# Eviction order in the hand-ordered section that joins the output projection to the FFN up-projection pipeline

A Trainium2 kernel in Tile, reviewed for correctness before it was run.

## The reference

~~~python
import jax, jax.numpy as jnp
from jax import lax
import numpy as np
D_MODEL = 1024
BATCH = 1
SEQ = 1024
DEPTH = 1
HEAD_DIM = 64
W_FOX = (D_MODEL * 3 // 8) // HEAD_DIM * HEAD_DIM
N_HEADS_FOX = W_FOX // HEAD_DIM
CONV_CH = D_MODEL // 4
W_DIL = D_MODEL - W_FOX - CONV_CH
N_HEADS_DIL = W_DIL // HEAD_DIM
DILATION_PAIRS = ((128, 1), (512, 4), (2048, 16))
CONV_K = 31
FFN_CONV_K = 3
D_FF = ((8 * D_MODEL // 3 + 127) // 128) * 128
Q_BLOCK = 128
EPS = 1e-6
OFF_QA = 0
OFF_KA = OFF_QA + W_FOX
OFF_VA = OFF_KA + W_FOX
OFF_FA = OFF_VA + W_FOX
OFF_QB = OFF_FA + N_HEADS_FOX
OFF_KB = OFF_QB + W_DIL
OFF_VB = OFF_KB + W_DIL
OFF_GV = OFF_VB + W_DIL
OFF_GG = OFF_GV + CONV_CH
N_IN = OFF_GG + CONV_CH
kernel_name = 'hybrid_fox_dilated_conformer_convffn'
def rmsnorm(x, g):
    xf = x.astype(jnp.float32)
    y = xf * lax.rsqrt(jnp.mean(xf * xf, axis=-1, keepdims=True) + EPS)
    return (y * g.astype(jnp.float32)).astype(x.dtype)
def layernorm(x, g, b):
    xf = x.astype(jnp.float32)
    mu = jnp.mean(xf, axis=-1, keepdims=True)
    xc = xf - mu
    y = xc * lax.rsqrt(jnp.mean(xc * xc, axis=-1, keepdims=True) + EPS)
    return (y * g.astype(jnp.float32) + b.astype(jnp.float32)).astype(x.dtype)
def causal_dwconv(x, w, b):
    k, c = w.shape
    y = lax.conv_general_dilated(x, w[:, None, :].astype(x.dtype), window_strides=(1,),
                                 padding=[(k - 1, 0)], dimension_numbers=('NWC', 'WIO', 'NWC'),
                                 feature_group_count=c)
    return y + b.astype(x.dtype)
def forgetting_attention(q, k, v, log_f):
    B, S, H, Dh = q.shape
    nb = S // Q_BLOCK
    c = jnp.cumsum(log_f, axis=1)
    c_k = jnp.transpose(c, (0, 2, 1))[:, :, None, :]
    qb = q.reshape(B, nb, Q_BLOCK, H, Dh).swapaxes(0, 1)
    cb = c.reshape(B, nb, Q_BLOCK, H).swapaxes(0, 1)
    kpos = jnp.arange(S)
    scale = Dh ** -0.5
    def block(args):
        qi, ci, i = args
        s = jnp.einsum('bqhd,bkhd->bhqk', qi, k, preferred_element_type=jnp.float32) * scale
        s = s + jnp.transpose(ci, (0, 2, 1))[..., None] - c_k
        qpos = i * Q_BLOCK + jnp.arange(Q_BLOCK)
        s = jnp.where(kpos[None, :] <= qpos[:, None], s, -jnp.inf)
        p = jax.nn.softmax(s, axis=-1)
        return jnp.einsum('bhqk,bkhd->bqhd', p.astype(v.dtype), v)
    o = lax.map(block, (qb, cb, jnp.arange(nb)))
    return o.swapaxes(0, 1).reshape(B, S, H, Dh)
def dilated_branch(q, k, v, window, dilation):
    B, S, H, Dh = q.shape
    blk = window // dilation
    span = blk * dilation
    sp = -(-S // span) * span
    nb = sp // span
    pad = ((0, 0), (0, sp - S), (0, 0), (0, 0))
    def strided(t):
        return jnp.pad(t, pad).reshape(B, nb, blk, dilation, H, Dh)
    qs, ks, vs = strided(q), strided(k), strided(v)
    def with_prev(t):
        prev = jnp.concatenate([jnp.zeros_like(t[:, :1]), t[:, :-1]], axis=1)
        return jnp.concatenate([prev, t], axis=2)
    kc, vc = with_prev(ks), with_prev(vs)
    s = jnp.einsum('bnqrhd,bnkrhd->bnrhqk', qs, kc, preferred_element_type=jnp.float32) * (Dh ** -0.5)
    qi = blk + jnp.arange(blk)
    ki = jnp.arange(2 * blk)
    delta = qi[:, None] - ki[None, :]
    band = (delta >= 0) & (delta <= blk)
    first = (jnp.arange(nb) == 0)[:, None, None] & (ki < blk)[None, None, :]
    valid = band[None] & ~first
    s = jnp.where(valid[None, :, None, None], s, -jnp.inf)
    m = jnp.max(s, axis=-1, keepdims=True)
    e = jnp.exp(s - m)
    l = jnp.sum(e, axis=-1)
    num = jnp.einsum('bnrhqk,bnkrhd->bnqrhd', e.astype(v.dtype), vc,
                     preferred_element_type=jnp.float32)
    num = num.reshape(B, sp, H, Dh)[:, :S]
    def to_seq(t):
        return jnp.transpose(t, (0, 1, 4, 2, 3)).reshape(B, sp, H)[:, :S]
    return num, to_seq(m[..., 0]), to_seq(l)
def dilated_mixture(q, k, v):
    parts = [dilated_branch(q, k, v, w, d) for (w, d) in DILATION_PAIRS]
    m_all = parts[0][1]
    for _, m, _ in parts[1:]:
        m_all = jnp.maximum(m_all, m)
    num = 0.0
    den = 0.0
    for n_p, m_p, l_p in parts:
        a = jnp.exp(m_p - m_all)
        num = num + a[..., None] * n_p
        den = den + a * l_p
    return (num / den[..., None]).astype(q.dtype)
def setup_inputs(seed: int = 0) -> dict:
    key = jax.random.key(seed)
    ks = jax.random.split(key, 20)
    f32 = jnp.float32
    def nrm(k, shape, scale):
        return jax.random.normal(k, shape, f32) * scale
    return {
        'x': nrm(ks[0], (BATCH, SEQ, D_MODEL), 1.0),
        'ln1_g': 1.0 + nrm(ks[1], (DEPTH, D_MODEL), 0.02),
        'w_in': nrm(ks[2], (DEPTH, D_MODEL, N_IN), D_MODEL ** -0.5),
        'b_forget': jax.random.uniform(ks[3], (DEPTH, N_HEADS_FOX), f32, 1.0, 4.0),
        'g_out_fox': 1.0 + nrm(ks[4], (DEPTH, W_FOX), 0.02),
        'g_out_dil': 1.0 + nrm(ks[5], (DEPTH, W_DIL), 0.02),
        'conv_w': nrm(ks[6], (DEPTH, CONV_K, CONV_CH), CONV_K ** -0.5),
        'conv_b': nrm(ks[7], (DEPTH, CONV_CH), 0.02),
        'cnorm_g': 1.0 + nrm(ks[8], (DEPTH, CONV_CH), 0.02),
        'cnorm_b': nrm(ks[9], (DEPTH, CONV_CH), 0.02),
        'w_o': nrm(ks[10], (DEPTH, D_MODEL, D_MODEL), D_MODEL ** -0.5),
        'ln2_g': 1.0 + nrm(ks[11], (DEPTH, D_MODEL), 0.02),
        'w_up': nrm(ks[12], (DEPTH, D_MODEL, 2 * D_FF), D_MODEL ** -0.5),
        'ffn_conv_w': nrm(ks[13], (DEPTH, FFN_CONV_K, 2 * D_FF), FFN_CONV_K ** -0.5),
        'ffn_conv_b': nrm(ks[14], (DEPTH, 2 * D_FF), 0.02),
        'w_down': nrm(ks[15], (DEPTH, D_FF, D_MODEL), D_FF ** -0.5),
        'g_final': 1.0 + nrm(ks[16], (D_MODEL,), 0.02),
    }
def reference(x, ln1_g, w_in, b_forget, g_out_fox, g_out_dil, conv_w, conv_b, cnorm_g, cnorm_b,
              w_o, ln2_g, w_up, ffn_conv_w, ffn_conv_b, w_down, g_final):
    B, S, _ = x.shape
    for l in range(DEPTH):
        h = rmsnorm(x, ln1_g[l])
        p = jnp.einsum('bsd,dn->bsn', h, w_in[l])
        qa = p[..., OFF_QA:OFF_KA].reshape(B, S, N_HEADS_FOX, HEAD_DIM)
        ka = p[..., OFF_KA:OFF_VA].reshape(B, S, N_HEADS_FOX, HEAD_DIM)
        va = p[..., OFF_VA:OFF_FA].reshape(B, S, N_HEADS_FOX, HEAD_DIM)
        log_f = jax.nn.log_sigmoid(p[..., OFF_FA:OFF_QB].astype(jnp.float32)
                                   + b_forget[l].astype(jnp.float32))
        ya = forgetting_attention(qa, ka, va, log_f).reshape(B, S, W_FOX)
        ya = rmsnorm(ya, g_out_fox[l])
        qb = p[..., OFF_QB:OFF_KB].reshape(B, S, N_HEADS_DIL, HEAD_DIM)
        kb = p[..., OFF_KB:OFF_VB].reshape(B, S, N_HEADS_DIL, HEAD_DIM)
        vb = p[..., OFF_VB:OFF_GV].reshape(B, S, N_HEADS_DIL, HEAD_DIM)
        yb = dilated_mixture(qb, kb, vb).reshape(B, S, W_DIL)
        yb = rmsnorm(yb, g_out_dil[l])
        yc = p[..., OFF_GV:OFF_GG] * jax.nn.sigmoid(p[..., OFF_GG:N_IN])
        yc = causal_dwconv(yc, conv_w[l], conv_b[l])
        yc = jax.nn.silu(layernorm(yc, cnorm_g[l], cnorm_b[l]))
        y = jnp.concatenate([ya, yb, yc], axis=-1)
        x = x + jnp.einsum('bsd,de->bse', y, w_o[l])
        h2 = rmsnorm(x, ln2_g[l])
        u = jnp.einsum('bsd,df->bsf', h2, w_up[l])
        u = causal_dwconv(u, ffn_conv_w[l], ffn_conv_b[l])
        hidden = jax.nn.silu(u[..., :D_FF]) * u[..., D_FF:]
        x = x + jnp.einsum('bsf,fd->bsd', hidden, w_down[l])
    return rmsnorm(x, g_final)
_first_inputs = setup_inputs
def setup_inputs(seed=0):
    import zlib
    import numpy as np
    out = dict(_first_inputs(seed))
    spreads = {}
    factors = {'g_out_fox': 5.617,
     'g_out_dil': 5.144,
     'conv_b': 5.781,
     'cnorm_g': 8.0,
     'cnorm_b': 8.0,
     'ln2_g': 4.691,
     'ffn_conv_b': 4.942,
     'g_final': 2.862}
    for name, (base, spread) in spreads.items():
        noise = np.random.default_rng([zlib.crc32(name.encode()), seed]).standard_normal(out[name].shape)
        drawn = base * np.exp(spread * noise) if base else spread * noise
        out[name] = __import__('jax').numpy.asarray(drawn.astype(out[name].dtype))
    for name, factor in factors.items():
        out[name] = (out[name] * factor).astype(out[name].dtype)
    return out
_narrow_inputs = setup_inputs
def setup_inputs(seed=0):
    out = dict(_narrow_inputs(seed))
    wider = {'g_out_fox': 3.61, 'g_out_dil': 3.62, 'cnorm_g': 4.6, 'cnorm_b': 4.33, 'g_final': 3.23}
    for name, times in wider.items():
        mean = out[name].mean()
        out[name] = (mean + times * (out[name] - mean)).astype(out[name].dtype)
    return out
_drawn_inputs = setup_inputs
def setup_inputs(seed=0):
    import zlib
    import numpy as np
    out = dict(_drawn_inputs(seed))
    spreads = {}
    factors = {}
    for name, (base, spread) in spreads.items():
        noise = np.random.default_rng([zlib.crc32(name.encode()), seed]).standard_normal(out[name].shape)
        drawn = base * np.exp(spread * noise) if base else spread * noise
        out[name] = __import__('jax').numpy.asarray(drawn.astype(out[name].dtype))
    for name, factor in factors.items():
        out[name] = (out[name] * factor).astype(out[name].dtype)
    return out
~~~

## The kernel before

This version deadlocked:

~~~text
DeadlockException: Deadlock detected!
Tile d26_6359 (needed by I-6360, InstDMACopy from kernel.py::947) is waiting for a slot of tag 'raw' of pool 'wp' (bufs=2); all of that tag's slots are held by d19_6182, d21_6237.
Tile d27_6381 (needed by I-6382, InstDMACopy from kernel.py::947) is waiting for a slot of tag 'rw2' of pool 'fp' (bufs=5); all of that tag's slots are held by d20_6206, d22_6261, d23_6283, d24_6309, d25_6332.
Tile ur1rb_6230 (needed by I-6255, InstTensorCopy from kernel.py::974) is waiting for a slot of tag 'rb' of pool 'cp' (bufs=1); all of that tag's slots are held by r2b_4792.
If the tiles on a line above must be live at the same time, raise bufs= for their tag or give some of them another tag.
  line 1221, in kernel: with tile.TileContext(nc) as tc:
~~~

Parts that the change does not touch are left out, as marked.

~~~python
from itertools import chain
from contextlib import ExitStack, nullcontext
import concourse.bass as bass
import concourse.tile as tile
from concourse import mybir
from concourse._compat import with_exitstack
F32 = mybir.dt.float32
F32R = mybir.dt.float32r
BF16 = mybir.dt.bfloat16
AF = mybir.ActivationFunctionType
ALU = mybir.AluOpType
PSUM = bass.MemoryType.PSUM
P = 128
S = 1024
D = 1024
DT = D // P
NT = S // P
HALF = 512
NFOX = 6
NPAIR = 3
DFF = 2816
NFF = DFF // P
EPS = 1e-6
BIG = 1e30
WS = (2, 2, 0.6, 2, 0.6, 2, 0.6, 2)
WT = (1.4, 1.0, 1.8, 1.4, 1.4, 1.4, 2.2, 0.2)
TOTAL = sum(WS) + sum((n // 2 + 1) * w for n, w in enumerate(WT))
AHEAD = (3, 1, 1), 2
F1 = (9, 12, 14, 18, 21, 23, 27, 30)
F3 = (2, 4, 6, 14, 1, 6, 10)
FE = (0, 6, 6, 5)
ORD = (1, 6, 7, 5, 4, 2, 3)
UORD = (1, 6, 5, 3, 2, 7, 4)
PARTS = ((0, 1, 2), (3, 4, 5), (6, 7, 8))
NPR = sum(len(g) for g in PARTS)
LAST = 2 * NPR
NL = NFF - LAST
C_LN1, C_LN2, C_GF, C_GFOX, C_GDIL = 0, 8, 16, 24, 27
C_CB, C_CNG, C_CNB, C_CW = 30, 32, 34, 36
C_FW = C_CW + 62
C_FB = C_FW + 3 * 44
C_BF = C_FB + 44
N_PAR = C_BF + NFOX
@with_exitstack
def hybrid_trunk(ctx: ExitStack, tc: tile.TileContext, xT, par, win, wvf, wo, wup, wdn,
                 tri, ident, dtab, outT):
    nc = tc.nc
    V, A, G, T = nc.vector, nc.scalar, nc.gpsimd, nc.tensor
    cp = ctx.enter_context(tc.tile_pool(name="cp", bufs=1))
    wp = ctx.enter_context(tc.tile_pool(name="wp", bufs=4))
    ap_ = ctx.enter_context(tc.tile_pool(name="ap", bufs=16))
    dram = ctx.enter_context(tc.tile_pool(name="dram", bufs=1, space=bass.MemoryType.DRAM))
    A.preload_act_table_set("natural_log_exp_and_others")
    prm = cp.tile([P, N_PAR], F32, name="prm")
    onf = cp.tile([P, P], F32, name="onf")
    V.memset(onf, 1.0)
    epst = cp.tile([P, 1], F32, name="epst")
# ... lines 58 to 62 left out
    def act_tile(name, dt=F32R):
        return ap_.tile([P, S], dt, tag="act", name=name, bufs=16)
    def pair_tile(name, shape=None, dt=F32R):
        return ap_.tile(shape or [P, S], dt, tag="pair", name=name, bufs=8)
    def load_w(src, kt, name, hi_eng=None):
        with tc.high_priority():
            raw = wp.tile([P, 4, P], F32, tag="raw", name=f"raw_{name}", bufs=2)
            nc.sync.dma_start(raw[:, 0:kt, :], src)
            hi = wp.tile([P, 4, P], F32R, tag="wh", name=f"wh_{name}", bufs=3)
            lo = wp.tile([P, 4, P], F32R, tag="wl", name=f"wl_{name}", bufs=3)
# ... lines 73 to 112 left out
    HS = [slice(0, HALF), slice(HALF, S)]
# ... lines 114 to 116 left out
    YORD = (6, 7, 0, 1, 2, 3, 4, 5)
    with ExitStack() as cb_:
        bp = cb_.enter_context(tc.tile_pool(name="bp", bufs=1))
        g1c = bp.tile([P, DT], F32, name="g1c")
        A.dma_start(g1c, par[:, C_LN1:C_LN1 + DT])
        A.dma_start(prm, par)
        idf = bp.tile([P, P], F32, name="idf")
        A.dma_start(idf, ident)
        trf = bp.tile([P, P], F32, tag="tr", name="trf", bufs=1)
        A.dma_start(trf, tri)
        idb = [bp.tile([P, P], BF16, name=f"idb{r}") for r in range(2)]
        mkb = [bp.tile([P, P], BF16, name=f"mkb{r}") for r in range(2)]
        ps1 = cb_.enter_context(tc.tile_pool(name="ps1", bufs=2, space=PSUM))
        def sp_tile(name, shape=None, dt=F32):
            return bp.tile(shape or [P, S], dt, tag="sp", name=name, bufs=6)
        def y_tile(name):
            return bp.tile([P, S], F32, tag="y", name=name, bufs=4)
        def mm_ps(name):
            return ps1.tile([P, HALF], F32, tag="mm", name=name, bufs=2)
        def s_ps(name):
            return ps1.tile([P, HALF], F32, tag="sc", name=name, bufs=5)
        def pt_ps(name):
            return ps1.tile([P, HALF], F32, tag="sc", name=name, bufs=5)
        def half_rsqrt(out, ps, n_mean, name):
            v = bp.tile([P, HALF], F32, tag="ph", name=f"{name}v", bufs=2)
            t = bp.tile([P, HALF], F32, tag="pl", name=f"{name}t", bufs=2)
# ... lines 143 to 145 left out
        acc = bp.tile([P, S], F32, tag="cbA", name="xacc", bufs=1)
# ... lines 147 to 149 left out
        for k in range(DT):
# ... lines 151 to 169 left out
            else:
                if k % 2 == 1:
                    sq = bp.tile([P, 2, S], F32, tag="VS", name=f"sq{k}", bufs=3)
                A.activation(sq[:, k % 2], xr, AF.Square)
                V.tensor_add(acc, acc, sq[:, k % 2])
        r1b = cp.tile([P, S], F32, tag="rb", name="r1b", bufs=1)
# ... lines 176 to 184 left out
        r1c = bp.tile([P, NT], F32, name="r1c")
# ... lines 186 to 230 left out
        fg = bp.tile([P, NT, NFOX], F32, name="fg")
        VS = [bp.tile([P, NT, 4, 64], F32R, tag="VS", name=f"VS{p}", bufs=3) for p in range(NPAIR)]
        gate_mul(0)
        taps = conv_taps(0)
        for t in range(NT):
# ... lines 236 to 242 left out
            vf = bp.tile([P, 390], F32, tag="ev", name=f"vf{t}", bufs=2)
# ... lines 244 to 251 left out
        def proj_q(pr, out):
            QH, QL = pair_tile(f"QH{pr}"), pair_tile(f"QL{pr}")
            out["Q"] = (QH, QL)
            w = load_chunk(win[pr if pr < 3 else pr + 3], 8, f"wq{pr}")
            for i in range(2):
                ps = mm_ps(f"qps{pr}_{i}")
                yield from mm_gen(ps, w, xs, HS[i])
                qs = bp.tile([P, HALF], F32, tag="ev", name=f"qs{pr}_{i}", bufs=2)
# ... lines 260 to 263 left out
        def proj_k(pr, out):
            KH, KL = pair_tile(f"KH{pr}"), pair_tile(f"KL{pr}")
            out["K"] = (KH, KL)
            w = load_chunk(win[pr + 3 if pr < 3 else pr + 6], 8, f"wk{pr}")
            for i in range(2):
                ps = mm_ps(f"kps{pr}_{i}")
                for n, _ in enumerate(mm_gen(ps, w, xs, HS[i])):
                    yield
                    if i == 0 and n == 3:
                        out.pop("late", lambda: None)()
                ks = bp.tile([P, HALF], F32, tag="ev", name=f"ks{pr}_{i}", bufs=2)
                V.tensor_mul(ks, ps, r1b[:, HS[i]])
# ... lines 276 to 278 left out
        def proj_v(pr, out):
            VSp = bp.tile([P, NT, 4, 64], F32R, tag="VS", name=f"VS{pr}", bufs=3)
# ... lines 281 to 291 left out
            for i in range(2):
                ps = mm_ps(f"vtps{pr}_{i}")
                yield from mm_gen(ps, w, xs, HS[i])
                vs = bp.tile([P, HALF], F32, tag="ev", name=f"vs{pr}_{i}", bufs=2)
# ... lines 296 to 298 left out
                vss.append(vs)
            out["late"] = lambda: turn_v(1, vss[1])
        def proj(pr, out):
            yield from proj_q(pr, out)
# ... lines 303 to 307 left out
        def attention(pr, a, bias, fox, y, ahead):
# ... lines 309 to 311 left out
            den = [bp.tile([P, 8], F32, tag="den", name=f"den{pr}_{f}", bufs=3) for f in range(2)]
            def scores(qi):
# ... lines 314 to 319 left out
                for c0 in range(0, nk, HALF):
# ... lines 321 to 323 left out
                    ps = [s_ps(f"s{nm}_{h}") for h in range(2)]
                    diag = fox and c0 + m == nk
                    terms = ((QH, KH), (QL, KH), (QH, KL))
                    for n, (q, k) in enumerate(terms):
                        for h, ro in heads:
                            T.matmul(ps[h][:, 0:m], lhsT=q[ro, qsl], rhs=k[ro, ks],
                                     start=n == 0, stop=n == 2 and not diag)
                    if diag:
                        for r in range(2):
# ... lines 333 to 335 left out
                    for h, _ in heads:
                        m2 = bp.tile([P, 1], F32, tag="mn", name=f"mn{nm}_{h}", bufs=8)
# ... lines 338 to 347 left out
            def sums(f):
# ... lines 349 to 351 left out
                row = bp.tile([8, P], F32, tag="tr", name=f"row{pr}_{f}", bufs=1)
                A.copy(row, tp[0:8, 0:P])
                nc.sync.dma_start(rdd[pr][f], row)
            def divide(i):
                r = bp.tile([P, 256], F32, tag="rdb", name=f"rdb{pr}_{i}", bufs=1)
# ... lines 357 to 360 left out
                yi = y[:, 256 * i:256 * i + 256]
                return lambda: V.tensor_mul(yi, yi, r)
            def turn(i, h, m):
                nm = f"{pr}_{i}_{h}_{m}"
# ... lines 365 to 371 left out
                ph = bp.tile([P, HALF], F32R, tag="ph", name=f"ph{nm}", bufs=2)
                pl = bp.tile([P, HALF], F32R, tag="pl", name=f"pl{nm}", bufs=2)
# ... lines 374 to 387 left out
            for i, h in steps:
                ro = slice(64 * h, 64 * h + 64)
                rx = slice(64 - 64 * h, 128 - 64 * h)
                if i < NT // 2 - 1 and pr >= 2:
                    yield from scores(2 * i + 2 + h)
                av = ps1.tile([P, 256], F32, tag="av", name=f"av{pr}_{i}_{h}", bufs=1)
# ... lines 394 to 398 left out
                for m in range(i + 1):
# ... lines 400 to 405 left out
                    prev = cur
                if i < NT // 2 - 1 and pr < 2:
                    yield from scores(2 * i + 2 + h)
                values(i, h, i, av, prev)
                tmp = bp.tile([P, 256], F32, tag="yt", name=f"yt{pr}_{i}_{h}", bufs=1)
# ... lines 411 to 413 left out
                if (i % 2, h) == (1, 1):
                    todo.pop()()
                    divide(i)()
                    a.get("half", lambda i: None)(i // 2)
        def mix(main, fill, units):
            due = 0.0
# ... lines 420 to 426 left out
        def small(name):
            return bp.tile([P, NT * NFOX], F32, name=name)
# ... lines 429 to 443 left out
        def decay_sums():
# ... lines 445 to 456 left out
            ct = bp.tile([nn, P], F32, name="ct")
            V.tensor_copy(ct, ctp[0:nn, 0:P])
            cd = dram.tile([NT, NFOX, P], F32, name="cd")
            nc.sync.dma_start(cd.rearrange("t h s -> (t h) s"), ct)
            return cd
        def decay(h):
            t = cp.tile([P, S], F32, tag="rb2", name=f"cb{h}", bufs=1) if h % 2 else \
                bp.tile([P, S], F32, tag="cbA", name=f"cb{h}", bufs=1)
# ... lines 465 to 467 left out
        def conv_norm(i):
            q, both = [], []
            def add():
                both.append(bp.tile([P, HALF], F32, tag="ev", name=f"cs{i}", bufs=2))
# ... lines 472 to 478 left out
            def squares():
                for c in range(2):
                    q.append(bp.tile([P, HALF], F32, tag="ph" if c else "pl", name=f"cq{i}{c}", bufs=2))
                    A.activation(q[c], yc[c][:, HS[i]], AF.Square)
                G.tensor_add(q[0], q[0], q[1])
            def scale():
                ps = pt_ps(f"cvar{i}")
                colsum(ps, q[0])
                rb = bp.tile([P, HALF], F32, tag="ev", name=f"crb{i}", bufs=2)
# ... lines 488 to 495 left out
        def group_norm(ys, i, name):
            q = [bp.tile([P, HALF], F32, tag=("pl", "ph")[c % 2], name=f"{name}q{i}{c}", bufs=2)
# ... lines 498 to 504 left out
            rb = bp.tile([P, HALF], F32, tag="ev", name=f"{name}r{i}", bufs=2)
# ... lines 506 to 510 left out
        def split(dst, src, g=None, halves=(0, 1)):
            for i in halves:
                t = ap_.tile([P, 2, HALF], F32R, tag="act", name=f"y{dst}_{i}", bufs=16)
# ... lines 514 to 533 left out
        rdd = [[dram.tile([8, P], F32, name=f"rdd{pr}_{f}") for f in range(2)] for pr in range(6)]
        ycd = [dram.tile([P, S], F32, name=f"ycd{c}") for c in range(2)]
# ... lines 536 to 549 left out
        def fill3():
            acc = cp.tile([P, S], F32, tag="rb2", name="rfacc", bufs=1)
            def squares(c, *hs):
                for h in hs:
                    q = acc[:, h] if c == 0 else bp.tile([P, HALF], F32, tag="ev", name=f"rfq{h.start}{c}", bufs=2)
# ... lines 555 to 557 left out
            def norm(i):
                ps = pt_ps(f"rfps{i}")
                colsum(ps, acc[:, HS[i]])
                rb = bp.tile([P, HALF], F32, tag="ev", name=f"rf{i}", bufs=2)
# ... lines 562 to 564 left out
            a, b = HS
            yield from after(proj_q(4, at[4]), {F3[0]: lambda: squares(0, a, b), F3[1]: lambda: squares(1, a),
                                                F3[2]: lambda: squares(2, a), F3[3]: lambda: norm(0)})
            yield from after(proj_v(4, at[4]), {F3[4]: lambda: squares(1, b), F3[5]: lambda: squares(2, b),
                                                F3[6]: lambda: norm(1)})
            yield from proj_k(4, at[4])
        def last_fill():
            for part in range(2):
                for e in range(DT):
                    yield from out(e, 0, part)
                    if part:
                        acc = r2b_[0][:, HS[0]]
                        q = bp.tile([P, HALF], F32, tag="ev", name=f"xq{e}", bufs=2) if e else acc
# ... lines 578 to 580 left out
                    elif e == 0:
                        r2b_.append(cp.tile([P, S], F32, tag="rb", name="r2b", bufs=1))
# ... lines 583 to 586 left out
        def start(pr):
            fox = pr < 3
            y = cp.tile([P, S], F32, tag="rb2", name="y4", bufs=1) if pr == 4 else y_tile(f"y{pr}")
# ... lines 590 to 592 left out
            else:
                if pr == 3:
                    st["tab"] = bp.tile([P, S], F32, tag="cbA", name="dil_tab", bufs=1)
# ... lines 596 to 635 left out
    fp = ctx.enter_context(tc.tile_pool(name="fp", bufs=1, reuse_waits="tile"))
    ps2 = ctx.enter_context(tc.tile_pool(name="ps2", bufs=8, space=PSUM, reuse_waits="tile"))
    def bank(name):
        return ps2.tile([P, HALF], F32, tag="up", name=name, bufs=8)
    def cb_tile(name, shape=None, dt=F32):
        return fp.tile(shape or [P, 2, HALF], dt, tag="cb", name=name, bufs=12)
    def x_tile(name):
        return fp.tile([P, 2, HALF], F32, tag="x", name=name, bufs=4)
    def ur_tile(name, shape=None):
        return fp.tile(shape or [P, S], F32, tag="ur", name=name, bufs=2)
    ring = []
    START = "RwwwwRw"
    def raw_tile(name, shape=None):
        ring.append(START[len(ring)] if len(ring) < len(START) else ring[-7])
        if ring[-1] == "R":
            return wp.tile(shape or [P, 4, P], F32, tag="raw", name=name, bufs=2)
        return fp.tile(shape or [P, 4, P], F32, tag="rw2", name=name, bufs=5)
    tb = [x_tile(f"tb{k}") for k in range(4)]
    sq2 = ur_tile("sq2", [P, 2, HALF])
    r2vt = cp.tile([P, 2, HALF], F32, tag="rb2", name="r2vt", bufs=1)
    comb = {}
    def half_pair(name, pool, dt=F32):
        if pool == "a":
            return ap_.tile([P, 2, HALF], dt, tag="act", name=name, bufs=16)
# ... lines 660 to 685 left out
    PROD = {1: "b11", 2: "b21", 3: "b22", 4: "t4", 5: "t1", 6: "t2", 7: "t3"}
    FULL = slice(0, HALF)
    wcount = [0]
    def wsplit(j, n, t, nk=4, eng=G):
        with tc.high_priority():
            wcount[0] += 1
            pool, tag, b = (fp, "x", 1) if wcount[0] % 4 == 0 else (wp, "", 3)
            hi = pool.tile([P, 4, P], F32R, tag=f"{tag}wh", name=f"wh{j}_{n}", bufs=b)[:, 0:nk]
            lo = pool.tile([P, 4, P], F32R, tag=f"{tag}wl", name=f"wl{j}_{n}", bufs=b)[:, 0:nk]
# ... lines 695 to 697 left out
    def prod(ps, n, w, x=None, first=True, **kw):
        x = x or [comb[PROD[n], k] for k in range(4)]
        x = [(t[:, 0, :], t[:, 1, :]) for t in x]
        for k in range(len(w)):
            mm3(ps, w[k], x[k], FULL, first and k == 0, k == len(w) - 1, **kw)
    free = {"a": 0, "c": 0}
    place = {(b, k): "c" if b in ("t2", "t3", "t4") else "a" for b in PROD.values() for k in range(4)}
    def slot_tile(name, shape, dt=F32):
        pool = max(free, key=lambda p: free[p])
        assert free[pool] > 0
        free[pool] -= 1
        if pool == "a":
            return ap_.tile(shape, dt, tag="act", name=name, bufs=16), pool
        return cb_tile(name, shape, dt), pool
    td = [dram.tile([P, 7, HALF], F32, tag=f"td{p}", name=f"td{p}") for p in range(NPR)]
    hd = [dram.tile([P, S], F32, tag=f"hd{p}", name=f"hd{p}") for p in range(NL)]
    def up(j, then):
        ws = wsum(j)
        urg, urv = ur_tile(f"urg{j}"), ur_tile(f"urv{j}")
        sc = cp.tile([P, 2, HALF], F32, tag="rb2", name=f"sc{j}", bufs=1)
        u1, u2 = sc[:, 0, :], sc[:, 1, :]
        h0, h1, g0, g1 = urv[:, HS[0]], urv[:, HS[1]], urg[:, HS[0]], urg[:, HS[1]]
        M = {}
        rules = [
            (1, (), lambda: A.copy(u1, M[1])),
            (2, (0,), lambda: V.tensor_add(g0, M[2], u1)),
            (6, (0,), lambda: V.tensor_add(u2, M[6], u1)),
            (5, (2,), lambda: V.tensor_add(h1, M[5], u2)),
            (3, (3,), lambda: V.tensor_add(g1, M[3], h1)),
            (7, (2,), lambda: V.tensor_add(h0, M[7], u2)),
            (5, (4, 5), lambda: V.tensor_add(h1, M[5], h0)),
            (4, (6,), lambda: V.tensor_sub(h0, h0, M[4])),
        ]
        done = set()
        def evict():
            for n, (m, need, f) in enumerate(rules):
                if n not in done and m in M and done.issuperset(need):
                    f()
                    done.add(n)
# ... lines 737 to 752 left out
    def cg_tile(j):
        return cp.tile([P, S], F32, tag="rb", name=f"cg{j}", bufs=1)
# ... lines 755 to 757 left out
    def store(j):
        if j >= LAST:
            return [lambda: nc.sync.dma_start(hd[j - LAST], cvs[j].rearrange("p i s -> p (i s)"))]
        if j % 2 == 0:
            return []
# ... lines 763 to 791 left out
    SORD = (1, 4, 6, 7, 5, 2, 3)
    FIRST, FRONT = 4, 3
    NP = len(SORD)
    ur, gated, tail = {}, {}, {}
    def after(j, n, new=None):
        urg, urv = ur[j]
        if n == 0:
            gated[j] = (new or cg_tile)(j), cv_tile(j)
        cg, cv = gated[j]
        if n == 0:
            conv_first(j, urv, cv, 1)
            conv_tap(j, urv, cv, 1, 1)
        elif n == 1:
            conv_first(j, urg, cg, 0)
            conv_tap(j, urv, cv, 1, 2)
        elif n == 2:
            conv_tap(j, urg, cg, 0, 1)
        elif n == 3:
            conv_tap(j, urg, cg, 0, 2)
        elif n == 4:
            A.activation(cg, cg, AF.Silu)
            V.tensor_mul(cv, cv, cg)
            tail[j] = store(j)
    def pipeline(n_last):
        hl, M, raw = {}, {}, {}
        def load(j, b):
            src = {11: wup[j][:, 0:4], 12: wup[j][:, 4:8], 21: wup[NFF + j][:, 0:4], 22: wup[NFF + j][:, 4:8]}[b]
            raw[j, b] = raw_tile(f"a{b}_{j}")
            nc.sync.dma_start(raw[j, b], src)
        def wsums(j, n):
            a11, a12, a21, a22 = (raw.get((j, b)) for b in (11, 12, 21, 22))
            if n == 1:
                raw[j, "s1"] = raw_tile(f"s1_{j}")
                V.tensor_add(raw[j, "s1"], a21, a22)
            elif n == 2:
                raw[j, "s2"] = raw_tile(f"s2_{j}")
                V.tensor_sub(raw[j, "s2"], raw[j, "s1"], a11)
            elif n == 3:
                V.tensor_sub(a21, a11, a21)
            else:
                raw[j, "s4"] = raw_tile(f"s4_{j}")
                V.tensor_sub(raw[j, "s4"], a12, raw[j, "s2"])
        SRC = {1: 11, 4: 22, 6: "s2", 7: 21, 5: "s1", 2: 12, 3: "s4"}
        def prep(g):
            j, n = FIRST + g // NP, SORD[g % NP]
            if j < n_last:
                hl[g] = wsplit(j, n, raw[j, SRC[n]], eng=G if (g - FRONT) % NP in (4, 5) else V)
        def evict(j, k):
            if k == 0:
                M[j, "u1"] = cp.tile([P, HALF], F32, tag="rb2", name=f"u1_{j}", bufs=1)
                A.copy(M[j, "u1"], M[j, "A"])
            elif k == 2:
                ur[j] = [None, ur_tile(f"urv{j}")]
                A.copy(ur[j][1][:, HS[0]], M[j, "A"])
            elif k == 3:
                h0 = ur[j][1][:, HS[0]]
                V.tensor_add(h0, M[j, 7], h0)
                V.tensor_sub(h0, h0, M[j, 4])
            elif k == 4:
                h1 = ur[j][1][:, HS[1]]
                A.copy(h1, M[j, "A"])
                V.tensor_add(h1, M[j, 7], h1)
            elif k == 5:
                ur[j][0] = ur_tile(f"urg{j}")
                V.tensor_add(ur[j][0][:, HS[0]], M[j, 2], M[j, "u1"])
            elif k == 6:
                A.copy(ur[j][0][:, HS[1]], M[j, "A"])
        for b in (11, 21, 22):
            load(FIRST, b)
        yield
        for n in (1, 2, 3):
            wsums(FIRST, n)
            yield
        load(FIRST, 12)
        wsums(FIRST, 4)
        for g in range(FRONT):
            yield
            prep(g)
        yield
        for j in range(FIRST, n_last):
            nxt = j + 1 < n_last
            for k, n in enumerate(SORD):
                g = (j - FIRST) * NP + k
                if k == 0:
                    M[j, "A"] = bank(f"mA_{j}")
                elif n in (4, 7, 2):
                    M[j, n] = bank(f"m{n}_{j}")
                if n in (4, 7, 2):
                    prod(M[j, n], n, hl[g])
                else:
                    prod(M[j, "A"], n, hl[g], first=n == 1, skip_group_check=True)
                if k:
                    evict(j, k - 1)
                elif j > FIRST:
                    evict(j - 1, 6)
                if nxt and k == 0:
                    load(j + 1, 11)
                    load(j + 1, 21)
                    load(j + 1, 22)
                if nxt and k == 3:
                    wsums(j + 1, 1)
                if nxt and k == 4:
                    wsums(j + 1, 2)
                if nxt and k == 5:
                    load(j + 1, 12)
                    wsums(j + 1, 3)
                prep(g + FRONT)
                if k < 4:
                    after(j - 1, k + 1)
                if k >= 4 and tail.get(j - 1):
                    tail[j - 1].pop(0)()
                if k == 6:
                    after(j, 0)
                    if nxt:
                        wsums(j + 1, 4)
        evict(n_last - 1, 6)
        for n in range(1, 5):
            after(n_last - 1, n)
        for f in tail[n_last - 1]:
            f()
    hc = {}
    jobs = [(g, n, p) for g in range(len(PARTS)) for n in ORD for p in PARTS[g]]
    loaded = {}
    def feed():
        while jobs and sum(free.values()):
            g, n, p = jobs.pop(0)
            i = ORD.index(n)
            c = (i + 1) // 2
            if (p, c) not in loaded:
                t = loaded[p, c] = x_tile(f"tr{p}_{c}")
                if c:
                    nc.sync.dma_start(t, td[p][:, 2 * c - 1:2 * c + 1, :])
                else:
                    nc.sync.dma_start(t[:, 0], td[p][:, 0, :])
            src = loaded[p, c][:, (i + 1) % 2 if c else 0]
            t, pool = slot_tile(f"hc{p}_{n}", [P, 2, HALF], F32R)
            hc[p, n] = t, pool
            A.copy(t[:, 0, :], src)
            (V if (i + p) % 3 else G).tensor_sub(t[:, 1, :], src, t[:, 0, :].bitcast(F32))
    def release(n):
        for k in range(4):
            free[place[PROD[n], k]] += 1
        feed()
    HT = ((0, 0), (1, 0), (0, 1), (1, 1), (2, 0), (2, 1), (3, 0), (3, 1))
    slots = [("o", e, 0) for e in range(DT)] + [(j, i, q) for j, i in HT for q in range(4)]
    pro = pipeline(NFF - 1)
    raws, ws_, ps_ = {}, {}, {}
    acc2 = r2b[:, HS[1]]
    g1 = [half_pair(f"g1_{k}", "c") for k in range(4)]
    b11, b21 = [[tb[k][:, r, :] for k in range(4)] for r in range(2)]
    b12, b22 = [[g1[k][:, r, :] for k in range(4)] for r in range(2)]
    def slot_load(s):
        j, i, q = slots[s]
        src = wo[i][:, 4:8] if j == "o" else wup[j + NFF * (q % 2)][:, 4 * (q // 2):4 * (q // 2) + 4]
        raws[s] = raw_tile(f"d{s}")
        nc.sync.dma_start(raws[s], src)
    def slot_prep(s):
        ws_[s] = wsplit("s", s, raws.pop(s), eng=G if s < 11 or s % 4 == 3 else V)
    def slot_mm(s):
        j, i, q = slots[s]
        w = ws_.pop(s)
        if j == "o":
            ps_[s] = bank(f"o{i}")
            prod(ps_[s], 0, w, x=y_last)
        elif i == 0:
            ps_[j, q] = bank(f"p{j}_{q}")
            prod(ps_[j, q], 1 if q < 2 else 2, w, skip_group_check=True)
        else:
            prod(ps_[j, q % 2], 5 if q < 2 else 3, w, first=False, skip_group_check=True)
    def slot_evict(s):
        j, i, q = slots[s]
        if j == "o":
            x = X(i, 1)
            V.tensor_add(x, ps_[s], x)
            A.activation(acc2 if i == 0 else r2vt[:, 1] if i == DT - 1 else sq2[:, i % 2], x, AF.Square)
            return 1
        if q < 2:
            return 0
        if (i, q) == (0, 2):
            ur[j] = [cp.tile([P, S], F32, tag=t, name=f"ur{j}{t}", bufs=1) for t in ("rb2", "rb")] if j == 1 else                 [ur_tile(f"ur{j}_{c}") for c in range(2)]
        u = ur[j][q - 2][:, HS[i]]
        if i == 0:
            A.copy(u, ps_[j, q])
            V.tensor_add(u, ps_[j, q - 2], u)
            return 1
        A.copy(u, ps_[j, q - 2])
        return 0
    def scaled(dst, e, i):
        V.scalar_tensor_tensor(dst, X(e, i), col(C_LN2 + e), r2b[:, HS[i]], op0=ALU.mult, op1=ALU.mult)
    def jobs_():
        for r, b in enumerate((b11, b21)):
            for k in range(4):
                def f(r=r, b=b, k=k):
                    scaled(b[k], 4 * r + k, 0)
                    comb_split(("b11", "b21")[r], k, b[k])
                yield 0, 2, f
        def norm():
            ps = bank("r2ps1")
            colsum(ps, acc2, r2vt[:, 1, :])
            rsqrt(r2b[:, HS[1]], ps, D, r2vt[:, 0, :], r2vt[:, 1, :])
        yield 9, 4, norm
        for k in range(4):
            def f(k=k):
                scaled(b12[k], k, 1)
                V.tensor_sub(b12[k], b12[k], b11[k])
                comb_split("t1", k, b12[k])
            yield 0, 3, f
        for k in range(4):
            def f(k=k):
                scaled(b22[k], 4 + k, 1)
                comb_split("b22", k, b22[k])
            yield 0, 2, f
        def combos(k):
            V.tensor_sub(b22[k], b22[k], b12[k])
            comb_split("t2", k, b22[k])
            yield 2
            V.tensor_sub(b11[k], b22[k], b11[k])
            comb_split("t3", k, b11[k])
            yield 2
            V.tensor_sub(b21[k], b22[k], b21[k])
            comb_split("t4", k, b21[k])
            yield 2
        def conv(j, new=None):
            for n in range(5):
                after(j, n, new)
                yield 2
        def stored(j):
            for f in tail[j]:
                f()
                yield 2
        def x_cg(j):
            return x_tile(f"cg{j}").rearrange("p i s -> p (i s)")
        for first, gen in ((0, combos(0)), (0, combos(1)), (21, conv(0, x_cg)), (0, combos(2)), (0, combos(3)),
                           (25, conv(1, x_cg)), (0, stored(1)), (0, pro_steps()), (33, conv(2))):
            while True:
                got = []
                def f(gen=gen, got=got):
                    got.append(next(gen, None))
                    return got[0]
                yield first, None, f
                if got[0] is None:
                    break
    def pro_steps():
        for n in range(5):
            next(pro)
            yield 1
    def spread():
        todo = jobs_()
        job = next(todo)
        for s in range(FRONT):
            slot_load(s)
        for s in range(FRONT):
            slot_prep(s)
            slot_load(s + FRONT)
        units = 0
        for s in range(len(slots)):
            units = min(units, 2) + 4
            slot_mm(s)
            if s:
                units -= slot_evict(s - 1)
            if 3 <= s < 2 + DT - 1:
                V.tensor_add(acc2, acc2, sq2[:, (s - 2) % 2])
                units -= 1
            n = s + FRONT
            if n < len(slots):
                slot_prep(n)
                units -= n >= 11 and n % 4 != 3
                if n + FRONT < len(slots):
                    slot_load(n + FRONT)
            else:
                next(pro)
                units -= 1
            while units > 0 and job and job[0] <= s:
                u = job[2]()
                units -= (job[1] if job[1] is not None else u) or 0
                job = next(todo, None)
        assert job is None
        slot_evict(len(slots) - 1)
        after(FIRST - 1, 0)
        drain(pro)
    with tc.manual_schedule(engines={nc.vector.engine, nc.scalar.engine, nc.gpsimd.engine}):
        spread()
    ur_last = up(NFF - 1, release)
    us_ = [cp.tile([P, 2, HALF], F32, tag="rb2", name="u2_0", bufs=1)]
    for g, prs in enumerate(PARTS):
        nk = len(prs)
        k0 = 2 * prs[0]
        for m in range(4):
            ka, kb = slice(k0, k0 + nk), slice(k0 + nk, k0 + 2 * nk)
            ws = wsum(f"d{g}_{m}", {11: wdn[m][:, ka], 12: wdn[m][:, kb],
                                    21: wdn[m + 4][:, ka], 22: wdn[m + 4][:, kb]}, nk)
            if (g, m) == (0, 1):
                gate(NFF - 1, *ur_last)
                ln_exp_set()
                us_.append(ur_tile("u2_1", [P, 2, HALF]))
            u2 = us_[m // 2][:, m % 2, :]
            c11, c12, c21, c22 = [X(m + 4 * r, i) for r in range(2) for i in range(2)]
            for n in ORD:
                w = wsplit(f"d{g}_{m}", n, ws[n], nk)
                ps = bank(f"d{n}_{g}_{m}")
                prod(ps, n, w, x=[hc[p, n][0] for p in prs])
                with tc.high_priority():
                    if n == 1 and g == 0:
                        A.copy(u2, ps)
                    for c in {1: (c11, u2), 2: (c11,), 3: (c12,), 4: (), 5: (c12, c22), 6: (u2,), 7: (c21, c22)}[n]:
                        if (n, g) != (1, 0) or c is not u2:
                            V.tensor_add(c, ps, c)
                    if n == 4:
                        V.tensor_sub(c21, c21, ps)
                if m == 3:
                    for p in prs:
                        free[hc[p, n][1]] += 1
                    feed()
            if g == len(PARTS) - 1:
                for c in (c12, c21, c22):
                    G.tensor_add(c, c, u2)
    hlast = []
    for j in range(NL):
        raw = x_tile(f"hr{j}").rearrange("p i s -> p (i s)")
        nc.sync.dma_start(raw, hd[j])
        hh, hl = (slot_tile(f"h{n}{j}", [P, S], F32R)[0] for n in "hl")
        hlast.append((hh, hl))
        for h in HS:
            A.copy(hh[:, h], raw[:, h])
            V.tensor_sub(hl[:, h], raw[:, h], hh[:, h].bitcast(F32))
    wl_ = []
    for e in range(DT):
        wt = slot_tile(f"wl{e}", [P, 2, 4, P], F32R)[0]
        raw = raw_tile(f"rl{e}")[:, 0:NL]
        nc.sync.dma_start(raw, wdn[e][:, LAST:NFF, :])
        A.copy(wt[:, 0, 0:NL], raw)
        V.tensor_sub(wt[:, 1, 0:NL], raw, wt[:, 0, 0:NL].bitcast(F32))
        wl_.append([(wt[:, 0, k, :], wt[:, 1, k, :]) for k in range(NL)])
    QW, QN = 256, S // 256
    def half_of(q):
        c = QW * q % HALF
        return QW * q // HALF, slice(c, c + QW)
    def finish(q, fa, sq):
        qsl = slice(QW * q, QW * q + QW)
        hsl = half_of(q)
        ps = bank(f"fps{q}")
        colsum(ps[:, 0:QW], fa[:, 0, :], *sq)
        rf_ = fa[:, 1, :]
        rsqrt(rf_, ps[:, 0:QW], D, fa[:, 2, :], fa[:, 3, :])
        for g in range(2):
            o = slot_tile(f"fo{q}_{g}", [P, 4, QW])[0]
            for e4 in range(4):
                x_ = X(4 * g + e4, *hsl)
                if e4 < 3 - (g and q == QN - 1):
                    V.scalar_tensor_tensor(o[:, e4, :], x_, col(C_GF + 4 * g + e4), rf_,
                                           op0=ALU.mult, op1=ALU.mult)
                else:
                    G.tensor_mul(o[:, e4, :], x_, rf_)
            nc.sync.dma_start(outT[4 * g:4 * g + 4, :, qsl].rearrange("e p s -> p e s"), o)
    todo = None
    free.update(a=12, c=8)
    for q in range(QN):
        qsl = slice(QW * q, QW * q + QW)
        fa = slot_tile(f"fa{q}", [P, 4, QW])[0]
        fs = slot_tile(f"fs{q}", [P, 4, QW])[0]
        facc = fa[:, 0, :]
        dl = []
        for e in range(DT):
            dl.append(bank(f"dl{q}_{e}"))
            if q == 0:
                for k in range(NL - 1):
                    mm3(dl[e][:, 0:QW], wl_[e][k], hlast[k], qsl, k == 0, False)
        for e in range(DT):
            ps = dl[e][:, 0:QW]
            for k in range(NL - 1 if q == 0 else 0, NL):
                mm3(ps, wl_[e][k], hlast[k], qsl, k == 0, k == NL - 1)
            x_ = X(e, *half_of(q))
            with tc.high_priority() if q == QN - 1 else nullcontext():
                V.tensor_add(x_, ps, x_)
                sq = facc
                if e > 0:
                    sq = fs[:, e % 4, :]
                A.activation(sq, x_, AF.Square)
                if 0 < e < (DT - 1 if q == QN - 1 else DT):
                    (V if q == QN - 1 and e > 5 else G).tensor_add(facc, facc, sq)
            if e % 4 == 3 or (q, e) == (QN - 1, DT - 2):
                A.activation(x_, x_, AF.Identity, scale=col(C_GF + e))
            if e == FE[q] and todo is not None:
                finish(*todo)
        todo = (q, fa, [sq] if q == QN - 1 else [])
    finish(*todo)
def kernel(x, ln1_g, w_in, b_forget, g_out_fox, g_out_dil, conv_w, conv_b, cnorm_g, cnorm_b,
           w_o, ln2_g, w_up, ffn_conv_w, ffn_conv_b, w_down, g_final):
    import numpy as np
    import concourse.bacc as bacc
    from concourse.bass_utils import run_bass_kernel_spmd
    def arr(a):
        return np.asarray(a, dtype=np.float32)
    def cols(v):
        return arr(v).reshape(-1, P).T
    def chunks(w):
        k, n = w.shape
        return np.ascontiguousarray(w.reshape(k // P, P, n // P, P).transpose(2, 1, 0, 3))
    wi = arr(w_in)[0]
    blocks = [wi[:, 0:384], wi[:, 384:768], wi[:, 1158:1542], wi[:, 1542:1926],
              wi[:, 2310:2566], wi[:, 2566:2822], wi[:, 1926:2310]]
    win = chunks(np.concatenate(blocks, axis=1))
    wvf = np.ascontiguousarray(wi[:, 768:1158].reshape(4, 2, P, 390).transpose(0, 2, 1, 3))
# ... lines 1195 to 1218 left out
    aps = {k: nc.dram_tensor(f"in_{k}", v.shape, F32, kind="ExternalInput").ap() for k, v in ins.items()}
    aps["outT"] = nc.dram_tensor("outT", (DT, P, S), F32, kind="ExternalOutput").ap()
# ... lines 1221 to 1225 left out
~~~

## The change

The up-projection of FFN column 1 borrows the `rb2` and `rb` buffers of pool `cp` for its two halves, and `rb` still holds the second norm's scale `r2b` while the normalised operands are being formed. The change takes the eviction of slot (1, 0, 3), which first writes the `rb` half, out of its fixed place after the next matmul. It queues that eviction as a job directly behind the last `scaled(b22[k], 4 + k, 1)`. `r2b` is then fully read before its buffer is claimed, and the rest of the unit-paced schedule keeps its positions.

~~~diff
--- before.py
+++ after.py
@@ -934,8 +934,9 @@
         feed()
     HT = ((0, 0), (1, 0), (0, 1), (1, 1), (2, 0), (2, 1), (3, 0), (3, 1))
     slots = [("o", e, 0) for e in range(DT)] + [(j, i, q) for j, i in HT for q in range(4)]
     pro = pipeline(NFF - 1)
+    LATE = slots.index((1, 0, 3))
     raws, ws_, ps_ = {}, {}, {}
     acc2 = r2b[:, HS[1]]
     g1 = [half_pair(f"g1_{k}", "c") for k in range(4)]
     b11, b21 = [[tb[k][:, r, :] for k in range(4)] for r in range(2)]
@@ -1000,8 +1001,9 @@
             def f(k=k):
                 scaled(b22[k], 4 + k, 1)
                 comb_split("b22", k, b22[k])
             yield 0, 2, f
+        yield LATE + 1, 1, lambda: slot_evict(LATE)
         def combos(k):
             V.tensor_sub(b22[k], b22[k], b12[k])
             comb_split("t2", k, b22[k])
             yield 2
@@ -1046,9 +1048,9 @@
         units = 0
         for s in range(len(slots)):
             units = min(units, 2) + 4
             slot_mm(s)
-            if s:
+            if s and s != LATE + 1:
                 units -= slot_evict(s - 1)
             if 3 <= s < 2 + DT - 1:
                 V.tensor_add(acc2, acc2, sq2[:, (s - 2) % 2])
                 units -= 1
~~~

## The check

The check is the build for the chip, then a run in the instruction-level simulator with its race detector on. The run must end, and the outputs must be finite and agree with the reference within bounds. The ways it can end:

A. it passes
B. a data race: two accesses to the same memory (SBUF, PSUM or DRAM) that nothing orders, a PSUM bank conflict among them
C. a semaphore race: a wait that different increments can meet, or an increment or clear that is not ordered with a wait and can change what the wait sees
D. deadlock or hang: instructions wait on each other for ever, whether the build finds the cycle, the simulator stops, or the run times out
E. NaN or inf turns up in an output or on the way
F. wrong values: finite, but they differ from the reference by more than the check allows
G. a read of memory that was never written or still holds another tile's data, or an access out of bounds
H. the build refuses the kernel: no space, an operand or instruction that the hardware rules do not allow, or a check of the builder such as low-precision accumulation
I. the chip stops the program with an error

## The review, before the run

**The moved eviction.** `slots` holds 8 "o" entries and then groups of four, so `LATE` = 15. Playing `units` through `spread()` puts b22 k=0,1 at s=14, k=2 at s=15 and k=3 at s=16. At s=16, units run 3, then 1 after b22 k=3, then 0 after the late job. The reported ids fit this replay: d22_6261, d23_6283, d24_6309, d25_6332, d26_6359 and d27_6381 all come out exactly from 12 matmuls, 4 ids per split and these jobs.

- `r2b`: its last reader is now traced before `A.copy(u, ps_[j, q])` writes `ur1rb`. The reported wait is gone.
- `ps_[1, 1]`: the late `V.tensor_add(u, ps_[j, q - 2], u)` is traced at s=16. The accumulating product 5 into that bank comes at s=21, so the value is still the product-1 sum.
- Banks: p0_0, p0_1, p1_0, p1_1 and p1_3 are live, five of eight, until p2_0 at s=24. Safe.
- `ur1` on `rb2`: `r2vt` is last used by `norm` at s=9, and the first write is at s=15. Safe.
- `ur2`: its writes at s=27 and s=28 follow conv(0) steps 1 and 3 at s=21 and s=22. Safe.
- `cg0` and `cg1`: `tb` tiles are free after combos(0) and (1) (s=18 and s=20) and combos(2) and (3) (s=25 and s=27). Safe.
- `cb`: `g1` plus t2, t3 and t4 peak at 12 of 12. Safe.
- `assert job is None`: the jobs run out by about s=38. Safe.

**What the old deadlock hid.** Scheduling stopped at s=16, so nothing beyond it has been tested. V, A and G run strictly in traced order inside `manual_schedule`; the earlier report, with d19 stuck behind the blocked copy, confirms it.

Continuing the replay: conv(0) at s=21–23, combos(2) and (3) at s=24–27, conv(1) at s=28–30, first stored(1) step at s=31. `tail[1]` is not shown, but the pipeline pops the lists of later columns only at k=4, 5, 6, so it likely has at most three entries.

With three entries:
- s=32: stored steps 2 and 3.
- s=33: `slot_prep(36)`, `slot_load(39)`, then three pipeline steps. These are the loads a11, a21, a22, then `s1`, then `s2`.

The ring pattern `RwwwwRw` has period 7, so these take indices 40 R, 41 w, 42 R, 43 w, 44 w. Tag `rw2` has five slots. When `V.tensor_sub(raw[j, "s2"], ...)` needs one, they are held by d37, d38, d39, a21_4 and s1_4. d37 is freed only by `slot_prep(37)`, traced at s=34. Its low part is on V (37 % 4 = 1), behind the blocked subtraction. V waits for itself.

The other lengths end the same way:
- Two entries: `s2` (index 44) is traced at s=33 against d37, d38, a11, a22, d39. d37 is again prepared at s=34.
- One entry: `s2` (index 43) is traced at s=32 against d36, d37, d38, a11, a22. d36 is prepared on V at s=33.

**A second doubtful place.** ur3_0 is first written by `slot_evict(34)` at s=35, and tag `ur` has two slots, both held by ur2. With three tail entries only conv(2) step 0 has been traced by s=34. urv of column 2 is still to be read in step 1, behind that eviction. With two entries, ur3_1 at s=36 precedes conv(2) step 3. If `conv_tap` is on V, as its unit cost suggests, this is another cycle.

Races and wrong values are unlikely to be reached: Tile orders accesses, and the data order is right where checked.

Least trusted: `pro_steps()` pacing against the seven-tile raw ring, at the write of `s2`.

Chances: A 5%, B 0.5%, C 0.5%, D 91%, E 0.5%, F 1%, G 0.5%, H 0.7%, I 0.3%.

Forecast: D

## The result

The version deadlocked.

~~~text
DeadlockException: Deadlock detected!
Tile s2_4_6677 (needed by I-6678, InstTensorTensor from kernel.py::828) is waiting for a slot of tag 'rw2' of pool 'fp' (bufs=5); all of that tag's slots are held by a21_4_6671, d37_6618, d38_6644, d39_6667, s1_4_6675.
Tile a11_5_6817 (needed by I-6818, InstDMACopy from kernel.py::820) is waiting for a slot of tag 'raw' of pool 'wp' (bufs=2); all of that tag's slots are held by a11_4_6669, a22_4_6673.
Tile ur3_0_6718 (needed by I-6720, InstTensorCopy from kernel.py::975) is waiting for a slot of tag 'ur' of pool 'fp' (bufs=2); all of that tag's slots are held by ur2_0_6521, ur2_1_6522.
If the tiles on a line above must be live at the same time, raise bufs= for their tag or give some of them another tag.
  line 1223, in kernel: with tile.TileContext(nc) as tc:
~~~

## The repair

A later version passed the same check. Against the failing version:

~~~diff
--- before.py
+++ after.py
@@ -929,20 +929,20 @@
             A.copy(t[:, 0, :], src)
             (V if (i + p) % 3 else G).tensor_sub(t[:, 1, :], src, t[:, 0, :].bitcast(F32))
     def release(n):
         for k in range(4):
             free[place[PROD[n], k]] += 1
         feed()
     HT = ((0, 0), (1, 0), (0, 1), (1, 1), (2, 0), (2, 1), (3, 0), (3, 1))
     slots = [("o", e, 0) for e in range(DT)] + [(j, i, q) for j, i in HT for q in range(4)]
     pro = pipeline(NFF - 1)
-    LATE = slots.index((1, 0, 3))
-    raws, ws_, ps_ = {}, {}, {}
+    LATE = [slots.index(s) for s in ((1, 0, 3), (3, 0, 2), (3, 0, 3))]
+    raws, ws_, ps_, gone = {}, {}, {}, set()
     acc2 = r2b[:, HS[1]]
     g1 = [half_pair(f"g1_{k}", "c") for k in range(4)]
     b11, b21 = [[tb[k][:, r, :] for k in range(4)] for r in range(2)]
     b12, b22 = [[g1[k][:, r, :] for k in range(4)] for r in range(2)]
     def slot_load(s):
         j, i, q = slots[s]
         src = wo[i][:, 4:8] if j == "o" else wup[j + NFF * (q % 2)][:, 4 * (q // 2):4 * (q // 2) + 4]
         raws[s] = raw_tile(f"d{s}")
         nc.sync.dma_start(raws[s], src)
@@ -955,18 +955,19 @@
             ps_[s] = bank(f"o{i}")
             prod(ps_[s], 0, w, x=y_last)
         elif i == 0:
             ps_[j, q] = bank(f"p{j}_{q}")
             prod(ps_[j, q], 1 if q < 2 else 2, w, skip_group_check=True)
         else:
             prod(ps_[j, q % 2], 5 if q < 2 else 3, w, first=False, skip_group_check=True)
     def slot_evict(s):
         j, i, q = slots[s]
+        gone.add(s)
         if j == "o":
             x = X(i, 1)
             V.tensor_add(x, ps_[s], x)
             A.activation(acc2 if i == 0 else r2vt[:, 1] if i == DT - 1 else sq2[:, i % 2], x, AF.Square)
             return 1
         if q < 2:
             return 0
         if (i, q) == (0, 2):
             ur[j] = [cp.tile([P, S], F32, tag=t, name=f"ur{j}{t}", bufs=1) for t in ("rb2", "rb")] if j == 1 else                 [ur_tile(f"ur{j}_{c}") for c in range(2)]
@@ -996,41 +997,45 @@
                 scaled(b12[k], k, 1)
                 V.tensor_sub(b12[k], b12[k], b11[k])
                 comb_split("t1", k, b12[k])
             yield 0, 3, f
         for k in range(4):
             def f(k=k):
                 scaled(b22[k], 4 + k, 1)
                 comb_split("b22", k, b22[k])
             yield 0, 2, f
-        yield LATE + 1, 1, lambda: slot_evict(LATE)
+        yield LATE[0] + 1, 1, lambda: slot_evict(LATE[0])
         def combos(k):
             V.tensor_sub(b22[k], b22[k], b12[k])
             comb_split("t2", k, b22[k])
             yield 2
             V.tensor_sub(b11[k], b22[k], b11[k])
             comb_split("t3", k, b11[k])
             yield 2
             V.tensor_sub(b21[k], b22[k], b21[k])
             comb_split("t4", k, b21[k])
             yield 2
         def conv(j, new=None):
             for n in range(5):
                 after(j, n, new)
                 yield 2
         def stored(j):
             for f in tail[j]:
                 f()
                 yield 2
+        def late():
+            for s in LATE[1:]:
+                slot_evict(s)
+                yield 1
         def x_cg(j):
             return x_tile(f"cg{j}").rearrange("p i s -> p (i s)")
         for first, gen in ((0, combos(0)), (0, combos(1)), (21, conv(0, x_cg)), (0, combos(2)), (0, combos(3)),
-                           (25, conv(1, x_cg)), (0, stored(1)), (0, pro_steps()), (33, conv(2))):
+                           (25, conv(1, x_cg)), (0, stored(1)), (32, conv(2)), (35, late()), (35, pro_steps())):
             while True:
                 got = []
                 def f(gen=gen, got=got):
                     got.append(next(gen, None))
                     return got[0]
                 yield first, None, f
                 if got[0] is None:
                     break
     def pro_steps():
@@ -1040,39 +1045,47 @@
     def spread():
         todo = jobs_()
         job = next(todo)
         for s in range(FRONT):
             slot_load(s)
         for s in range(FRONT):
             slot_prep(s)
             slot_load(s + FRONT)
         units = 0
+        def work(units):
+            nonlocal job
+            while units > 0 and job and job[0] <= s:
+                u = job[2]()
+                units -= (job[1] if job[1] is not None else u) or 0
+                job = next(todo, None)
+            return units
         for s in range(len(slots)):
             units = min(units, 2) + 4
+            if slots[s][0] == 3 and slots[s][1]:
+                while LATE[-1] not in gone:
+                    work(1)
             slot_mm(s)
-            if s and s != LATE + 1:
+            if s and s - 1 not in LATE:
                 units -= slot_evict(s - 1)
             if 3 <= s < 2 + DT - 1:
                 V.tensor_add(acc2, acc2, sq2[:, (s - 2) % 2])
                 units -= 1
             n = s + FRONT
             if n < len(slots):
                 slot_prep(n)
                 units -= n >= 11 and n % 4 != 3
                 if n + FRONT < len(slots):
                     slot_load(n + FRONT)
             else:
+                units = work(99)
+                assert job is None
                 next(pro)
-                units -= 1
-            while units > 0 and job and job[0] <= s:
-                u = job[2]()
-                units -= (job[1] if job[1] is not None else u) or 0
-                job = next(todo, None)
+            units = work(units)
         assert job is None
         slot_evict(len(slots) - 1)
         after(FIRST - 1, 0)
         drain(pro)
     with tc.manual_schedule(engines={nc.vector.engine, nc.scalar.engine, nc.gpsimd.engine}):
         spread()
     ur_last = up(NFF - 1, release)
     us_ = [cp.tile([P, 2, HALF], F32, tag="rb2", name="u2_0", bufs=1)]
     for g, prs in enumerate(PARTS):
@@ -1188,19 +1201,19 @@
         return arr(v).reshape(-1, P).T
     def chunks(w):
         k, n = w.shape
         return np.ascontiguousarray(w.reshape(k // P, P, n // P, P).transpose(2, 1, 0, 3))
     wi = arr(w_in)[0]
     blocks = [wi[:, 0:384], wi[:, 384:768], wi[:, 1158:1542], wi[:, 1542:1926],
               wi[:, 2310:2566], wi[:, 2566:2822], wi[:, 1926:2310]]
     win = chunks(np.concatenate(blocks, axis=1))
     wvf = np.ascontiguousarray(wi[:, 768:1158].reshape(4, 2, P, 390).transpose(0, 2, 1, 3))
-    wo = chunks(arr(w_o)[0])
+    wo = np.ascontiguousarray(chunks(arr(w_o)[0])[:, :, [6, 7, 0, 1, 2, 3, 4, 5], :])
     wup = chunks(arr(w_up)[0])
     wdn = chunks(arr(w_down)[0])
     order = [2 * p + r for g in PARTS for r in range(2) for p in g] + list(range(LAST, NFF))
     wdn = np.ascontiguousarray(wdn[:, :, order, :])
     par = np.concatenate([
         cols(ln1_g), cols(ln2_g), cols(g_final), cols(g_out_fox), cols(g_out_dil),
         cols(conv_b), cols(cnorm_g), cols(cnorm_b),
         arr(conv_w)[0].T.reshape(2, P, 31).transpose(1, 0, 2).reshape(P, 62),
         arr(ffn_conv_w)[0].T.reshape(44, P, 3).transpose(1, 0, 2).reshape(P, 132),
~~~

## Which parts matter

Each of these was run through the same check:

- the repair without its part at lines 1064 to 1197 (from `next(pro)`) of the failing version: gave wrong values ("output 0 (1, 1024, 1024): relative error 1.403e+00 (under 2e-2 is asked for); farthest at (0, 505, 808): -12.701719284057617 for 7.361515998840332")

## Why

**The fault.** `spread()` starts the column-4 pipeline while the raw-weight ring still holds tiles not yet prepared. V, A and G sit in `tc.manual_schedule`, so an instruction placed too early holds back everything traced after it on its engine.

**The count.** `slots` has 8 + 32 = 40 entries, so `d0` to `d39` take ring indices 0 to 39. The pattern `START = "RwwwwRw"` repeats every seven.

- d36 to d39 are all `w`.
- a11_4 (40) is `R`, a21_4 (41) `w`, a22_4 (42) `R`, s1_4 (43) `w` and s2_4 (44) `w`.
- `rw2` has five slots, so s2_4 needs the slot of d37.

`slot_load(n + FRONT)` loads d37 at s=31, d38 at s=32 and d39 at s=33. In trip 33 `pro_steps()` follows at once. The ids run d39_6667, a11_4_6669, a21_4_6671, a22_4_6673, s1_4_6675, s2_4_6677 with no gap for a matmul.

The waiter `V.tensor_sub(raw[j, "s2"], raw[j, "s1"], a11)` is therefore traced at s=33. The holder d37 is last read in `slot_prep(37)`, traced at s=34, with `eng` equal to V because 37 % 4 is 1. V waits for the slot of d37, which cannot be freed before V's own later work.

**The other two lines.**

- ur3_0 is first written by `slot_evict(34)` at s=35. Only 39 ids lie between I-6678 and ur3_0_6718. Two matmul slots with banks take 26 and one split takes 4. The remaining 9 fit pipeline steps 4 and 5 plus `after(2, 0)`. So the ur2 reads in `after(2, 1)` to `after(2, 3)` come after the waiter: a second inversion. Whether it deadlocks alone was not run.
- a11_5 is only a consequence. Its holders a11_4 and a22_4 are read by `prep(0)` and `prep(1)`, which precede `load(j + 1, 11)` in code but are traced after the blocked writes of s2_4 and ur3_0.

By the same id count a12_4 (45) and s4_4 (46) were also traced by s=34. They need d38 and d39, which are prepared at s=35 and s=36, so they came too early as well.

**The repair.** It corrects the order and adds no slots.

- `(35, pro_steps())` at the end of the job list puts the pipeline steps behind `slot_prep(37)`. Carrying the units on from three at s=33, conv(2) ends at s=35, and three pipeline steps follow `slot_prep(39)` at s=36. The last two run in `work(99)` at s=37. By then the readers of every slot they need have been traced.
- `(32, conv(2)), (35, late())` puts the ur2 reads before the first write of ur3.
- `LATE`, `gone` and the `while LATE[-1] not in gone` loop force evictions 34 and 35 before `slot_mm(36)`. That matmul adds product 5 to the bank of p3_0, which eviction 34 must read first.
- `units = work(99)` and its assert keep all five steps ahead of the bare `next(pro)`.

**A second fault.** The run without the part at lines 1064 to 1197 got past the deadlock and gave wrong values, relative error 1.403e+00. That part holds the change from the inline `while` to `work(units)`, possibly with the inserted `units = work(99)`, and the reordered `wo`. By reading, the loop changes alter no order: `pro_steps()` and the bare `next(pro)` advance the same generator, so with or without them s=37 traces pipeline steps 4 and 5 and then `prep(0)`. So the `wo` line decides: its order `[6, 7, 0, 1, 2, 3, 4, 5]` equals `YORD`. It has nothing to do with the deadlock, but the failing version also carried the unpermuted `wo`, and the deadlock hid that. The `wo` line was not run by itself.

## On a chip

The build stops, so no program reaches a chip. If the same waits were emitted, the vector engine would wait on its own later work, which is a case of the unsatisfiable dependencies that the Trainium skill's page "Debugging Trainium Hangs" names among the causes of kernel-level hangs. The `wo` order is host data, so by the code it would give wrong numbers on a chip too.

## The review in hindsight

The forecast was right, and the step that decided it was carrying the replay on past s=16, where the old deadlock had stopped scheduling. Its three-entry case placed `s2` at s=33 and named the five holders as d37, d38, d39, a21_4 and s1_4, which is the tool's list. It also named the ur3_0 wait, with only conv(2) step 0 traced before it.

One small gap: it stopped at `s2`. The next two ring tiles, a12_4 and s4_4, need d38 and d39 and were also traced too early. A repair aimed only at `s2` could have stopped at them.

"Races and wrong values are unlikely to be reached" holds for the first failure, yet a wrong `wo` order lay behind it. The host line that builds `wo` was left out, so that could not be read.

## What to carry to other kernels

When a change removes one deadlock, replay the hand-ordered schedule beyond the old stopping point, because nothing after it has been tested. For each first write of a ring tile that a hand-ordered engine makes or waits for, list the tiles that hold the tag's `bufs` slots and check that at least one of them has its last readers traced before that engine's instruction, on every hand-ordered engine that reads it. When several users share a ring, do this where one hands over to the next. A deadlock can also hide wrong values, so compare the host's weight order with the order in which the kernel consumes it.
